# A change to a kernel

A Trainium2 kernel in raw Bass. Each change is traced through the code before it is run; then its result is given, and at the end why.

## The inputs

From the reference program:

~~~python
D_MODEL = 1024
BATCH = 1
SEQ = 128
DEPTH = 1
DEC_BATCH = 1
DEC_SEQ = 512
PAST_LEN = 128
GRID_W = 64
HEAD_DIM = 64
N_HEADS = 8
N_KV_HEADS = 2
ATTN_W = N_HEADS * HEAD_DIM
KV_W = N_KV_HEADS * HEAD_DIM
D_CONV = D_MODEL // 2
MIX_W = ATTN_W + D_CONV
IN_W = ATTN_W + 2 * KV_W + 2 * D_CONV
CONV_WIDTH = 31
CONV_PAD = CONV_WIDTH // 2
Q_BLOCK = 128
ROPE_THETA = 10000.0
ROPE_AXIS_DIM = HEAD_DIM // 2
N_EXPERTS = 16
CAPACITY_FACTOR = 2
D_FF_EXPERT = 1024
EPS = 1e-6
kernel_name = "hybrid_dit_gqa_conformer_ecmoe_step"
_drawn_inputs = setup_inputs
def setup_inputs(seed: int = 0) -> dict:
    key = jax.random.key(seed)
    ks = jax.random.split(key, 24)
    f32 = jnp.float32
    nrm = lambda k, s, sc: jax.random.normal(k, s, f32) * sc
    gain = lambda k, s: 1.0 + 0.05 * jax.random.normal(k, s, f32)
    return {
        "x_prompt": nrm(ks[0], (BATCH, SEQ, D_MODEL), 1.0),
        "x_sample": nrm(ks[1], (DEC_BATCH, DEC_SEQ, D_MODEL), 1.0),
        "c": nrm(ks[2], (DEC_BATCH, D_MODEL), 1.0),
        "c_ctx": nrm(ks[3], (D_MODEL,), 1.0),
        "cache_k": nrm(ks[4], (DEC_BATCH, DEPTH, PAST_LEN, N_KV_HEADS, HEAD_DIM), 1.0),
        "cache_v": nrm(ks[5], (DEC_BATCH, DEPTH, PAST_LEN, N_KV_HEADS, HEAD_DIM), 1.0),
        "w_mod": nrm(ks[6], (DEPTH, D_MODEL, 6 * D_MODEL), 0.5 * D_MODEL ** -0.5),
        "b_mod": nrm(ks[7], (DEPTH, 6 * D_MODEL), 0.01),
        "g_pre_mix": gain(ks[8], (DEPTH, D_MODEL)),
        "g_post_mix": gain(ks[9], (DEPTH, D_MODEL)),
        "g_pre_ffn": gain(ks[10], (DEPTH, D_MODEL)),
        "g_post_ffn": gain(ks[11], (DEPTH, D_MODEL)),
        "w_in": nrm(ks[12], (DEPTH, D_MODEL, IN_W), D_MODEL ** -0.5),
        "q_norm": gain(ks[13], (DEPTH, HEAD_DIM)),
        "k_norm": gain(ks[14], (DEPTH, HEAD_DIM)),
        "conv_w": nrm(ks[15], (DEPTH, CONV_WIDTH, D_CONV), CONV_WIDTH ** -0.5),
        "conv_b": nrm(ks[16], (DEPTH, D_CONV), 0.01),
        "conv_ln_g": gain(ks[17], (DEPTH, D_CONV)),
        "conv_ln_b": nrm(ks[18], (DEPTH, D_CONV), 0.01),
        "w_out": nrm(ks[19], (DEPTH, MIX_W, D_MODEL), MIX_W ** -0.5),
        "w_router": nrm(ks[20], (DEPTH, D_MODEL, N_EXPERTS), D_MODEL ** -0.5),
        "w_gate": nrm(ks[21], (DEPTH, N_EXPERTS, D_MODEL, D_FF_EXPERT), D_MODEL ** -0.5),
        "w_up": nrm(ks[22], (DEPTH, N_EXPERTS, D_MODEL, D_FF_EXPERT), D_MODEL ** -0.5),
        "w_down": nrm(ks[23], (DEPTH, N_EXPERTS, D_FF_EXPERT, D_MODEL), D_FF_EXPERT ** -0.5),
    }
def setup_inputs(seed=0):
    import zlib
    import numpy as np
    out = dict(_drawn_inputs(seed))
    spreads = {}
    factors = {'g_post_ffn': 3.901, 'q_norm': 8.0, 'conv_b': 2.798, 'conv_ln_b': 2.85}
    for name, (base, spread) in spreads.items():
        noise = np.random.default_rng([zlib.crc32(name.encode()), seed]).standard_normal(out[name].shape)
        drawn = base * np.exp(spread * noise) if base else spread * noise
        out[name] = __import__('jax').numpy.asarray(drawn.astype(out[name].dtype))
    for name, factor in factors.items():
        out[name] = (out[name] * factor).astype(out[name].dtype)
    return out
~~~

## The kernel

This version passes the check below. Parts that the changes do not touch are left out, as marked.

~~~python
import numpy as np
import concourse.bass as bass
import concourse.mybir as mybir
P = 128
D = 1024
KC = D // P
NLAT, NCTX = 512, 128
NTOK = NLAT + NCTX
LT = NLAT // P
NT = NTOK // P
HD, NH, NKV = 64, 8, 2
AW, KVW, DC = NH * HD, NKV * HD, 512
CC = DC // P
CD = CC - 2
TAPS, PAD = 31, 15
NE, F = 16, 1024
CL, CP = 2 * NLAT // NE, 2 * NCTX // NE
CS = CL + CP
EPS = 1e-6
PRODS = 3
HALF = 512
MOD_CHUNKS = 6 * KC
RING = 8
PRE = 6
GROUP = 4
UNITS = 6
QR = 32
GS = -(-CS // QR)
CSP = GS * QR
QN = D // (GS + 1)
CU = PAD + NLAT + PAD + NCTX + PAD
CY = NLAT + PAD + NCTX
CTX_Y = NLAT + PAD
TILES = [4, 0, 1, 2, 3]
SCAT0 = 16 * NT
def tok(i):
    return slice(i * P, (i + 1) * P)
def ycols(i):
    return slice(CTX_Y, CTX_Y + P) if i == LT else slice(i * P, (i + 1) * P)
def build(nc, a, outs):
    F32, U32 = mybir.dt.float32, mybir.dt.uint32
    ALU, ACT, AX = mybir.AluOpType, mybir.ActivationFunctionType, mybir.AxisListType
    def sb(name, shape, dt=F32):
        return nc.alloc_sbuf_tensor(name, shape, dt)
    def sem(name):
        return nc.alloc_semaphore(name)
    ring = sb("ring", [P, RING, KC * HALF])
    scratch = ring[:, PRE:RING, :].rearrange("p s n -> p (s n)")
    xn = scratch[:, 0:NT * D].rearrange("p (t d) -> p t d", d=D)
    xjunk = scratch[:, NT * D:(NT + 1) * D]
    at = 0
# ... lines 52 to 66 left out
    kT = sb("kT", [P, NTOK + P])
# ... lines 68 to 80 left out
    mod = sb("mod", [P, MOD_CHUNKS, 2])
    a1 = sb("a1", [P, KC, 2])
    a2 = sb("a2", [P, KC, 2])
# ... lines 84 to 103 left out
    topv = sb("topv", [NE, CS])
    topi = sb("topi", [NE, CS], U32)
# ... lines 106 to 110 left out
    affT = kT[0:NE, 0:NTOK]
# ... lines 112 to 123 left out
    attnT = big[:, 4:8, :]
    flat = big[:].rearrange("p c n -> p (c n)")
    BUF = KC * CSP
    xT = [flat[:, i * BUF:(i + 1) * BUF].rearrange("p (c n) -> p c n", n=CSP) for i in range(2)]
# ... lines 128 to 130 left out
    a2x = flat[:, 5 * BUF:5 * BUF + KC * CS].rearrange("p (c n) -> p c n", n=CS)
    gq = flat[0:NE, 5 * BUF + KC * CS:5 * BUF + KC * CS + GS * P].rearrange("p (r n) -> p r n", n=P)
    assert 5 * BUF + KC * CS + GS * P <= KC * NTOK
    sh2x = v[:].rearrange("p t n -> p (t n)")[:, 0:KC * CS].rearrange("p (c n) -> p c n", n=CS)
# ... lines 135 to 138 left out
    ps = nc.alloc_psum_tensor("ps", [P, 8, 512], F32)
    def two(bank):
        return ps[:, bank:bank + 2, :].rearrange("p b n -> p (b n)")[:, 0:GS * QN]
    PCND = 0
    PB_MOD = 2 * KC
    PG = PB_MOD + MOD_CHUNKS
    PCB = PG + 4 * KC
    PLG, PLB, PROWS = PCB + CC, PCB + 2 * CC, PCB + 3 * CC
    table = nc.dram_tensor("norm_rows", [NTOK, D], F32).ap()
    accum = nc.dram_tensor("expert_sum", [NTOK, D], F32).ap()
# ... lines 149 to 152 left out
    def cols(w, c0, n):
        return w[:, c0:c0 + n].rearrange("(k p) n -> p k n", p=P)
# ... lines 155 to 160 left out
    U_GT, U_A, U_KV, U_Q, U_MOD, U_WO = 4, 5, 6, 7, 8, 16
    NPRE = len(pre_units)
    assert NPRE % PRE == 0
    def slot(s, n=HALF):
        return ring[:, s, 0:KC * (n if n < HALF else HALF)].rearrange("p (k n) -> p k n", n=n)
    landed = [sem(f"landed{s}") for s in range(RING)]
# ... lines 167 to 194 left out
    ln_mm, ln_cen, ln_sq_ok, ln_rs_ok, ln_yn, ln_th, conv_ok = (
        sem(n) for n in ("ln_mm", "ln_cen", "ln_sq_ok", "ln_rs_ok", "ln_yn", "ln_th", "conv_ok"))
# ... lines 197 to 199 left out
    x2T_mm, h2_act, h2_dve, rt_mm, rt_mx, rt_ex, aff_ok, affT_mm, affT_ok = (
        sem(n) for n in ("x2T_mm", "h2_act", "h2_dve", "rt_mm", "rt_mx", "rt_ex", "aff_ok", "affT_mm", "affT_ok"))
# ... lines 202 to 212 left out
    act_step, dve_step, zero_ok = sem("act_step"), sem("dve_step"), sem("zero_ok")
    def stepper(eng, s):
        count = [0]
        def step(ins):
            count[0] += 1
            ins.then_inc(s, 1)
            eng.wait_ge(s, count[0])
        return step
    heads = [(t, i, h) for t, i in enumerate(TILES) for h in range(NH)]
    NU = len(heads)
    BETWEEN = {9: "mod8", 11: "mod9", 13: "mod10", 15: "mod11", 27: "mean", 29: "var", 31: "rstd",
               34: "gain0", 35: "gain1"}
    CONV_AT = range(2, 26, 2)
    LN_SQ_AT = 28
    SILU_AT, GATE_AT = 33, 38
# ... lines 228 to 237 left out
    def _(sp):
        sp.dma_start(prow[0:KC, :], a["c"][0].rearrange("(c p) -> c p", p=P)).then_inc(cond_in, 16)
        sp.dma_start(prow[KC:2 * KC, :], a["c_ctx"].rearrange("(c p) -> c p", p=P)).then_inc(cond_in, 16)
        for n, src in enumerate(pre_units):
# ... lines 242 to 251 left out
            if n == PRE:
# ... lines 253 to 255 left out
                for h in range(NH + NKV):
                    src_ = a["q_norm" if h < NH else "k_norm"]
                    sp.dma_start(gain[:, h * HD:(h + 1) * HD], src_[0:1, :].to_broadcast([P, HD])).then_inc(tab_in, 16)
                sp.dma_start(wr[:], a["w_router"][0].rearrange("(k p) e -> p k e", p=P)).then_inc(wr_in, 16)
                sp.dma_start(pick2, a["pick2"]).then_inc(pick2_in, 16)
            if n >= PRE:
                sp.wait_ge(pre_used, n - PRE + 1)
            sp.dma_start(slot(n % PRE, src.shape[2]), src).then_inc(landed[n % PRE], 16)
        def unit(j, w, e, half):
            src = a[w][0, e].rearrange("(h k p) n -> h p k n", p=P, h=2)[half]
            sp.dma_start(slot(j % RING, D), src).then_inc(landed[j % RING], 16)
        for half in range(2):
            sp.wait_ge(units_used, half + 1)
            unit(half, "w_gate", 0, half)
        def group(b, last):
            for q in range(GROUP):
                e = b * GROUP + q
                n = 2 + UNITS * q
                for w, after in (("w_up", 0), ("w_gate", 1), ("w_down", 0)):
                    if after and last and q == GROUP - 1:
                        continue
                    for half in range(2):
                        sp.wait_ge(units_used, b * (GROUP * UNITS) + (n + 1))
                        unit(n, w, e + after, half)
                        n += 1
# ... lines 281 to 292 left out
    def _(pool):
        step = stepper(pool, pool_step)
# ... lines 295 to 298 left out
        def root(n, src, dst, scale, ready, value, done):
            pool.wait_ge(ready, value)
            tmp = ms[:, n[0]:n[1]]
            step(nc.gpsimd.tensor_scalar(tmp, src, scale, EPS, ALU.mult, ALU.add))
            nc.gpsimd.tensor_tensor(dst, tmp, nhalf[:].to_broadcast([P, n[1] - n[0]]), ALU.pow).then_inc(done, 1)
# ... lines 304 to 314 left out
        def conv(n):
            for k in range(taps[0], min(TAPS, taps[0] + n)):
                pool.wait_ge(prod_ok, k + 1)
                if k > 1:
                    pool.wait_ge(add_ok, k - 1)
                nc.gpsimd.tensor_tensor(y[:, CC - 1, :], y[:, CC - 1, :], taps_out[:, k % PRODS, :], ALU.add).then_inc(add_ok, 1)
            taps[0] = min(TAPS, taps[0] + n)
        taps2 = [1]
        def conv2(n):
            for k in range(taps2[0], min(TAPS, taps2[0] + n)):
                pool.wait_ge(prod2_ok, k + 1)
                if k > 1:
                    pool.wait_ge(add2_ok, k - 1)
                nc.gpsimd.tensor_tensor(y[:, CC - 2, :], y[:, CC - 2, :], taps_out2[:, k % PRODS, :], ALU.add).then_inc(add2_ok, 1)
            taps2[0] = min(TAPS, taps2[0] + n)
# ... lines 330 to 339 left out
        for t in range(NT):
# ... lines 341 to 345 left out
            if t == 3:
                pool.wait_ge(ln_ms, 1)
                nc.gpsimd.tensor_tensor(ln_rs[:], ln_m[:], nhalf[:].to_broadcast([P, NT]), ALU.pow).then_inc(ln_rs_ok, 1)
            pool.wait_ge(rowsum_ok, t + 1)
            if t >= 1:
# ... lines 351 to 353 left out
            nc.gpsimd.tensor_copy(rinv_rep.rearrange("p (h d) -> p h d", d=HD),
                                  rinv[:, t, :].unsqueeze(2).to_broadcast([P, NH, HD])).then_inc(rep_ok, 1)
        for t in range(NT):
            for n, ready, done in ((NT + t, oss_ok, ors_ok), (2 * NT + t, xss_ok, xrs_ok)):
# ... lines 358 to 360 left out
        def gather(q, value, gvalue, first):
            pool.wait_ge(picked, value)
            if not first:
                pool.wait_ge(xgT_mm, gvalue)
            pool.sem_inc(pool_turn, 1)
            nc.gpsimd.indirect_dma_start(
                out=xg[0:CS, q % 2, :], out_offset=None, in_=table,
                in_offset=bass.IndirectOffsetOnAxis(ap=idx_of[q][:, :1], axis=0)).then_inc(gathered[q % 2], 16)
# ... lines 369 to 371 left out
        gather(1, 2, 0, True)
        def group(b, last):
            for q in range(GROUP):
                e = b * GROUP + q
                if not (last and q >= 2):
                    gather((q + 2) % GROUP, e + 3, e + 1, False)
                pool.wait_ge(ye_act, e + 2)
                pool.wait_ge(ye_dve, e * GS + 2 * GS)
                pool.wait_ge(scattered, e * 16 + SCAT0)
                pool.sem_inc(pool_turn, 1)
                nc.gpsimd.indirect_dma_start(
                    out=accum, out_offset=bass.IndirectOffsetOnAxis(ap=idx_of[q][:, :1], axis=0),
                    in_=ys[:, q % 2, :], in_offset=None, compute_op=ALU.add).then_inc(scattered, 16)
# ... lines 385 to 394 left out
    def _(act):
        step = stepper(act, act_step)
# ... lines 397 to 399 left out
        nc.scalar.activation(cond_t[:], pcol[:, 0:2 * KC], ACT.Tanh, scale=0.5).then_inc(cond_tanh, 1)
        def mod_rows(m, bank, dst):
            act.wait_ge(mod_mm, m + 1)
            if m % 4 >= 2:
                act.wait_ge(modrow_mm, m - 1)
            nc.scalar.activation(dst[:, m % 2, :], ps[:, bank, :], ACT.Copy).then_inc(modrow_ok, 1)
        mod_rows(0, 2, modrow_a)
        mod_rows(1, 3, modrow_a)
# ... lines 408 to 414 left out
        for c in range(0, KC, 2):
            act.wait_ge(xT_mm, c + 1)
            nc.scalar.activation(big[:, c, 0:NLAT], ps[:, 4 + c % 4, :], ACT.Identity,
                                 scale=a1[:, c, 0:1], bias=mod[:, c, 0:1]).then_inc(hT_act, 1)
        act.wait_ge(xT_mm, KC + 1)
        for c in range(4):
            nc.scalar.activation(big[:, c, NLAT:NTOK], ps[:, 0, c * P:(c + 1) * P], ACT.Identity,
                                 scale=a1[:, c, 1:2], bias=mod[:, c, 1:2]).then_inc(hT_act, 1)
        for c in range(CC):
            act.wait_ge(glu_mm, c + 1)
# ... lines 425 to 430 left out
        def products(n):
            for k in range(taps[0], min(TAPS, taps[0] + n)):
                if k == 0:
                    nc.scalar.activation(y[:, c3, :], u[:, c3, 0:CY], ACT.Identity, scale=cw[:, 0, c3:c3 + 1],
                                         bias=pcol[:, PCB + c3:PCB + c3 + 1]).then_inc(prod_ok, 1)
                else:
                    if k > PRODS:
                        act.wait_ge(add_ok, k - PRODS)
                    nc.scalar.activation(taps_out[:, k % PRODS, :], u[:, c3, k:k + CY], ACT.Copy,
                                         scale=cw[:, k, c3:c3 + 1]).then_inc(prod_ok, 1)
            taps[0] = min(TAPS, taps[0] + n)
# ... lines 442 to 455 left out
        def copies(t):
# ... lines 457 to 463 left out
            nc.scalar.activation(qk[:, t % 2, 0:AW].rearrange("p (j g d) -> p g j d", g=2, d=HD),
                                 ps[:, 4 + t % 2, :].rearrange("p (g j d) -> p g j d", g=2, d=HD), ACT.Copy).then_inc(qkv_cp, 1)
            nc.scalar.activation(qk[:, t % 2, AW:NTOK], ps[:, 6 + t % 2, 0:KVW], ACT.Copy).then_inc(qkv_cp, 1)
            nc.scalar.activation(v[:, i if i < LT else NT, :], ps[:, 6 + t % 2, KVW:2 * KVW], ACT.Copy).then_inc(qkv_cp, 1)
            act.wait_ge(qkv_cp, 3 * t + 2)
# ... lines 469 to 471 left out
        def transposed(t):
            i = TILES[t]
            act.wait_ge(qkT_mm, 2 * (t + 1))
            nc.scalar.activation(qT[:, :, tok(i)], ps[:, t % 2, :].rearrange("p (j n) -> p j n", n=P), ACT.Copy).then_inc(qkT_cp, 1)
            at = NTOK if i == LT else i * P
            nc.scalar.activation(kT[:, at:at + P], ps[:, 2, 0:P], ACT.Copy).then_inc(qkT_cp, 1)
        for t in range(NT):
            products(4)
            copies(t)
            if t == 1:
                act.wait_ge(rope_ok, 1)
                act.dma_start(new_k[0, 0].rearrange("s h d -> s (h d)"), qk[:, 0, AW:NTOK]).then_inc(new_k_done, 16)
            products(2)
            if t >= 1:
# ... lines 486 to 492 left out
        def g_out(base, n, bank):
            act.wait_ge(g_mm, base + n + 1)
            nc.scalar.activation(gtile[:, n // 2, (n % 2) * 512:(n % 2 + 1) * 512], ps[:, bank, :], ACT.Copy).then_inc(g_ok, 1)
        def exp(n):
            t, i, h = heads[n]
            w = P if i == LT else NTOK
            act.wait_ge(max_ok, n + 1)
            if n < 2:
                act.wait_ge(conv_pool, 1)
            else:
                act.wait_ge(t_mm, n - 1)
            s = s_buf[n]
            step(nc.scalar.activation(prob[:, n % 2, 0:w], ps[:, s:s + 2, :].rearrange("p b n -> p (b n)")[:, 0:w],
                                      ACT.Exp, bias=nmax[:, n:n + 1], accum_out=rsum[:, n:n + 1]))
            act.sem_inc(exp_ok, 1)
        def first_four(n):
            w = P if heads[n][1] == LT else 512
            act.wait_ge(t_mm, n + 1)
            if n >= 4:
                act.wait_ge(pv_mm, (n - 4) // 2 + 1)
            elif n == 0:
                act.wait_ge(qkT_mm, 2 * NT)
            nc.scalar.activation(probT[:, n % 4, 0:w], ps[:, 4, 0:w], ACT.Copy).then_inc(pt_act, 1)
        def sums_out(t):
            act.wait_ge(rinvT_mm, t + 1)
            if t >= 1:
                act.wait_ge(o_norm, t)
            nc.scalar.activation(rinvT, ps[:, 7, :], ACT.Copy).then_inc(rinvT_ok, 1)
        for n in range(NU + 4):
# ... lines 522 to 532 left out
            if n == LN_SQ_AT:
                act.wait_ge(ln_cen, 2)
                nc.scalar.activation(ln_sq[:, :, 0:NLAT], y[:, :, 0:NLAT], ACT.Square).then_inc(ln_sq_ok, 1)
                nc.scalar.activation(ln_sq[:, :, NLAT:NTOK], y[:, :, CTX_Y:CY], ACT.Square).then_inc(ln_sq_ok, 1)
            c = n - SILU_AT
            if 0 <= c < CC:
# ... lines 539 to 547 left out
            if n >= NH + 1 and (n - 1) % NH == 0:
                sums_out((n - 1) // NH - 1)
        def squares(t):
            for half in range(2):
                act.wait_ge(out_mm, 2 * t + half + 1)
                if half == 0 and t >= 2:
                    act.wait_ge(table_in[t % 2], 16 * (t // 2))
                elif half == 0:
                    act.wait_ge(modrow_mm, 12)
                n = NT + t
                dst = (ss, ss2)[half][:, n:n + 1]
                step(nc.scalar.activation(rows[:, t % 2, half * HALF:(half + 1) * HALF], ps[:, 2 * (t % 2) + half, :],
                                          ACT.Square, scale=D ** -0.5, accum_out=dst))
                act.sem_inc(oss_ok, 1)
        def epilogue(t):
            i = TILES[t]
            n = 2 * NT + t
            for half in range(2):
                act.wait_ge(x1_ok, 2 * t + half + 1)
                dst = (ss, ss2)[half][:, n:n + 1]
                step(nc.scalar.activation(rows[:, t % 2, half * HALF:(half + 1) * HALF], x[:, i, half * HALF:(half + 1) * HALF],
                                          ACT.Square, scale=D ** -0.5, accum_out=dst))
                act.sem_inc(xss_ok, 1)
            act.wait_ge(x2T_mm, 2 * t + 1)
            nc.scalar.activation(big[:, 0:4, tok(i)], ps[:, 4, :].rearrange("p (c n) -> p c n", n=P), ACT.Copy).then_inc(h2_act, 1)
            act.wait_ge(xrs_ok, t + 1)
            nc.scalar.activation(rows[:, t % 2, :], x[:, i, :], ACT.Copy, scale=rs[:, n:n + 1]).then_inc(xn2_ok, 1)
            act.wait_ge(xn2_ok, t + 1)
            act.dma_start(table[tok(i), :], rows[:, t % 2, :]).then_inc(table_in[t % 2], 16)
            act.wait_ge(rt_mx, t + 1)
            step(nc.scalar.activation(rt_exp[:, t % 2, :], rlog[:, t % 2, :], ACT.Exp, bias=rt_max[:, t:t + 1],
                                      accum_out=rt_sum[:, t:t + 1]))
            act.sem_inc(rt_ex, 1)
# ... lines 581 to 588 left out
        nc_tanh()
        def group(b, last):
            for q in range(GROUP):
                e = b * GROUP + q
                end = last and q == GROUP - 1
                act.wait_ge(hidT_mm, e + 1)
                hp = ps[:, 6, :].rearrange("p (b n) -> p b n", n=P)
                nc.scalar.activation(hid[:, 0:4, :], hp[:, :, 0:CSP], ACT.Copy).then_inc(hidc_act, 1)
                nc.scalar.activation(hid[:, 6:8, 0:2 * QR].rearrange("p h (r t) -> p r h t", r=2),
                                     hp[:, :, CSP:P].rearrange("p (r h) t -> p r h t", r=2), ACT.Copy).then_inc(hidc_act, 1)
                if not end:
                    act.wait_ge(units_used, e * UNITS + (RING + 6))
# ... lines 601 to 603 left out
                act.wait_ge(scattered, e * 16 + (SCAT0 - 16))
                nc.scalar.activation(ys[:, q % 2, 0:GS * QN], two(4)[0:CS, :], ACT.Copy).then_inc(ye_act, 1)
        with act.Fori(0, NE // GROUP - 1) as b:
            group(b, False)
# ... lines 608 to 619 left out
    def _(pe):
        def used(ins, unit):
            ins.then_inc(units_used if unit >= NPRE - PRE else pre_used, 1)
        def wait_unit(n):
            pe.wait_ge(landed[n % PRE], 16 * (n // PRE + 1))
        def T(out, in_, k=P):
            return nc.tensor.transpose(out, in_, ident[0:k, 0:k])
# ... lines 627 to 629 left out
        def modulate(n, bank):
            unit = n if n < 4 else U_MOD + n - 4
            wait_unit(unit)
            w = slot(unit % PRE)
            for k in range(KC):
                q = 32 * (k % 4)
                ins = nc.tensor.matmul(ps[q:q + 32, bank, :], cond[:, k, :], w[:, k, :], start=(k < 4), stop=(k >= 4))
            ins.then_inc(mod_mm, 1)
            pe.wait_ge(mod_mm, n + 1)
            pe.sem_inc(units_used if unit >= NPRE - PRE else pre_used, 1)
        def mod_columns(n, bank, at, src):
            pe.wait_ge(modrow_ok, n + 1)
            for m in range(4):
                ins = nc.tensor.matmul(ps[:, bank, at + 2 * m:at + 2 * m + 2], src[:, n % 2, m * P:(m + 1) * P], sel[:],
                                       start=True, stop=True)
            ins.then_inc(modrow_mm, 1)
        def latent_xT(c):
            for i in range(LT):
                ins = T(ps[:, 4 + c % 4, tok(i)], xn[:, i, c * P:(c + 1) * P])
            ins.then_inc(xT_mm, 1)
# ... lines 650 to 676 left out
        for m in range(2 * CC):
            unit = U_GT + m // CC
            wait_unit(unit)
            if m >= CC:
                pe.wait_ge(gt_ok, 2 * (m - CC + 1))
# ... lines 682 to 717 left out
        def transpose_qk(t):
            pe.wait_ge(rope_ok, t + 1)
            if t >= 1:
                pe.wait_ge(qkT_cp, 2 * t)
            for j in range(4):
                ins = T(ps[:, t % 2, j * P:(j + 1) * P],
                        qk[:, t % 2, j * P:(j + 1) * P])
            ins.then_inc(qkT_mm, 1)
            T(ps[:, 2, 0:P], qk[:, t % 2, AW:NTOK]).then_inc(qkT_mm, 1)
        for t in range(NT):
            project(t)
# ... lines 729 to 737 left out
        def g_tile(layer, n, bank):
            g, half = n // 2, n % 2
            for c in range(4):
                col = gcol[:, layer, 4 * half + c, g:g + 1]
                ins = T(ps[:, bank, c * P:(c + 1) * P], col.to_broadcast([P, P]))
            ins.then_inc(g_mm, 1)
# ... lines 744 to 771 left out
        def scores(n):
            t, i, h = heads[n]
            free(n)
            s = s_buf[n]
            p0 = HD * (h // 4)
            q = qT[p0:p0 + HD, h % 4, tok(i)]
            if i == LT:
                nc.tensor.matmul(ps[:, s, 0:P], q, kT[p0:p0 + HD, NTOK:NTOK + P], start=True, stop=True).then_inc(s_mm, 1)
            else:
                nc.tensor.matmul(ps[:, s, :], q, kT[p0:p0 + HD, 0:512], start=True, stop=True)
                nc.tensor.matmul(ps[:, s + 1, 0:P], q, kT[p0:p0 + HD, 512:640], start=True, stop=True).then_inc(s_mm, 1)
        def between(what):
            free(what)
# ... lines 785 to 809 left out
        def after(what):
            if what.startswith("mod"):
                mod_columns(int(what[3:]), s_buf[what] + 1, 0, modrow_b)
        def transpose_p(n):
            pe.wait_ge(exp_ok, n + 1)
            if n > 0:
                pe.wait_ge(pt_act, n)
                if n_lat(n):
                    pe.wait_ge(pt_dve, n_lat(n))
            if heads[n][1] == LT:
                T(ps[:, 4, 0:P], prob[:, n % 2, 0:P]).then_inc(t_mm, 1)
                return
            for kc in range(NT):
                ins = T(ps[:, 4 + kc // 4, (kc % 4) * P:(kc % 4 + 1) * P], prob[:, n % 2, kc * P:(kc + 1) * P])
            ins.then_inc(t_mm, 1)
# ... lines 825 to 841 left out
        def transpose_sums(t):
            pe.wait_ge(rep_ok, t + 1)
            if t >= 1:
                pe.wait_ge(rinvT_ok, t)
            for j in range(4):
                ins = T(ps[:, 7, j * P:(j + 1) * P], rinv_rep[:, j * P:(j + 1) * P])
            ins.then_inc(rinvT_mm, 1)
        scores(0)
        for n in range(NU + 3):
            if n + 1 in BETWEEN:
                between(BETWEEN[n + 1])
            if n + 1 < NU:
                scores(n + 1)
            if n + 1 in BETWEEN:
                after(BETWEEN[n + 1])
            if n < NU:
                transpose_p(n)
            if n % 2 == 0 and 2 <= n <= NU:
                values(n // 2 - 1)
            if n >= NH and n % NH == 0:
                transpose_sums(n // NH - 1)
        def out_project(t):
            i = TILES[t]
            s = 2 * (t % 2)
            if t == 0:
                pe.wait_ge(exp_ok, NU)
                pe.wait_ge(o_norm, NT)
            for n in range(2):
                if t >= 2:
                    pe.wait_ge(x1_ok, 2 * (t - 2) + n + 1)
                unit = U_WO + n
                wait_unit(unit)
                w = slot(unit % PRE)
                for k in range(KC):
                    if t == 0 and n == 0 and k == 4:
                        pe.wait_ge(conv_ok, 1)
                    lhs = attnT[:, k, tok(i)] if k < 4 else y[:, k - 4, ycols(i)]
                    ins = nc.tensor.matmul(ps[:, s + n, :], lhs, w[:, k, :], start=(k == 0), stop=(k == KC - 1))
                ins.then_inc(out_mm, 1)
                if t == NT - 1:
                    pe.wait_ge(out_mm, 2 * t + n + 1)
                    pe.sem_inc(units_used, 1 + n * (RING - PRE))
        def route(t):
            i = TILES[t]
            g = 1 if i == LT else 0
            for half in range(2):
                pe.wait_ge(x1_ok, 2 * t + half + 1)
                if t >= 1:
                    pe.wait_ge(h2_act if half == 0 else h2_dve, t)
                elif half == 0:
                    pe.wait_ge(pt_act, NU)
                    pe.wait_ge(pt_dve, NU - NH)
                for c in range(4):
                    ins = T(ps[:, 4 + half, c * P:(c + 1) * P], x[:, i, half * HALF + c * P:half * HALF + (c + 1) * P])
                ins.then_inc(x2T_mm, 1)
            if t == 0:
                pe.wait_ge(wra_ok, 1)
            else:
                pe.wait_ge(rt_mx, t)
            for k in range(KC):
                if k == 0:
                    pe.wait_ge(h2_act, t + 1)
                if k == 4:
                    pe.wait_ge(h2_dve, t + 1)
                ins = nc.tensor.matmul(ps[:, 6, 0:NE], big[:, k, tok(i)], wra[:, g, k, :], start=(k == 0), stop=(k == KC - 1))
            ins.then_inc(rt_mm, 1)
        def transpose_aff(t):
            pe.wait_ge(aff_ok, t + 1)
            if t >= 1:
                pe.wait_ge(affT_ok, t)
            else:
                pe.wait_ge(rinvT_ok, NT)
            T(ps[0:NE, 7, 0:P], aff[:, t % 2, :]).then_inc(affT_mm, 1)
        for t in range(NT):
            out_project(t)
            if t >= 1:
                route(t - 1)
                if t >= 2:
                    transpose_aff(t - 2)
        route(NT - 1)
        transpose_aff(NT - 2)
        transpose_aff(NT - 1)
        pe.wait_ge(h2_act, NT)
        pe.wait_ge(h2_dve, NT)
        for n in range(4):
            g_tile(1, n, 2 + n)
        pe.wait_ge(top_ok, 1)
        T(ps[0:CS, 7, 0:NE], topf[:], NE).then_inc(topT_mm, 1)
        pe.wait_ge(top_ok, 2)
        for r in range(GS):
            ins = T(ps[:, 6, r * NE:(r + 1) * NE], gq[:, r, :], NE)
        ins.then_inc(topT_mm, 1)
        def product(x_, w, half, bank):
            out = two(bank)
            for k in range(4):
                c = 4 * half + k
                for qd, g, lo, n in ((3, 0, 0, QN), (0, 0, 0, 2 * QN), (1, 1, 0, 2 * QN), (3, 1, QN, QN), (2, 2, 0, 2 * QN),
                                     (0, 0, 2 * QN, QN), (3, 2, 2 * QN, QN), (1, 1, 2 * QN, QN), (2, 2, 2 * QN, QN)):
                    src = w[:, k, GS * QN:D] if qd == GS else w[:, k, lo:lo + n]
                    ins = nc.tensor.matmul(out[qd * QR:(qd + 1) * QR, lo:lo + n], x_[:, c, g * QR:(g + 1) * QR], src,
                                           start=(c == 0 and lo % HALF == 0), stop=(c == KC - 1 and not (qd == GS and lo == 0)))
            ins.then_inc(units_used, 1)
        def transpose_x(q, value):
            pe.wait_ge(gathered[q % 2], value)
            for c in range(KC):
                ins = T(ps[:, 6 + c // 4, (c % 4) * CS:(c % 4 + 1) * CS], xg[0:CS, q % 2, c * P:(c + 1) * P], CS)
            ins.then_inc(xgT_mm, 1)
# ... lines 949 to 952 left out
        for half in range(2):
            pe.wait_ge(landed[half], 16 * (NPRE // PRE + 1))
            product(xT[0], slot(half, D), half, 0)
        def group(b, last):
            for q in range(GROUP):
                e = b * GROUP + q
                def unit(n):
                    j = 2 + UNITS * q + n
                    uses = NPRE // PRE if j % RING < PRE else 0
                    pe.wait_ge(landed[j % RING], b * (16 * GROUP * UNITS // RING) + 16 * (uses + j // RING + 1))
                    return slot(j % RING, D)
# ... lines 964 to 988 left out
    def _(dve):
        V = nc.vector
        step = stepper(dve, dve_step)
# ... lines 992 to 1006 left out
        def both(ap):
            return ap.unsqueeze(2).to_broadcast([P, ap.shape[1], 2])
# ... lines 1009 to 1021 left out
        V.tensor_scalar(cw[:].rearrange("p t c -> p (t c)"), ps[:, 3, 0:TAPS * CC], 0.5, None, ALU.mult).then_inc(pcols, 1)
        V.tensor_copy(kT[:, NLAT:NTOK], ps[:, 3, P:2 * P]).then_inc(pcols, 1)
        for c in range(CC):
            dve.wait_ge(glu_mm, CC + c + 1)
# ... lines 1026 to 1033 left out
        def conv(n):
            for k in range(taps[0], min(TAPS, taps[0] + n)):
                for c in range(CD):
                    if k == 0:
                        V.tensor_scalar(y[:, c, :], u[:, c, 0:CY], cw[:, 0, c:c + 1], pcol[:, PCB + c:PCB + c + 1],
                                        ALU.mult, ALU.add).then_inc(conv_dve_step, 1)
                    else:
                        dve.wait_ge(conv_dve_step, CD * (k - 1) + c + 1)
                        V.scalar_tensor_tensor(y[:, c, :], u[:, c, k:k + CY], cw[:, k, c:c + 1], y[:, c, :],
                                               ALU.mult, ALU.add).then_inc(conv_dve_step, 1)
            taps[0] = min(TAPS, taps[0] + n)
# ... lines 1045 to 1048 left out
        NHH = NH + NKV
# ... lines 1050 to 1079 left out
        def head_max(n):
            w = P if heads[n][1] == LT else NTOK
            dve.wait_ge(s_mm, n + 1)
            s = s_buf[n]
            V.tensor_reduce(nmax[:, n:n + 1], ps[:, s:s + 2, :].rearrange("p b n -> p (b n)")[:, 0:w], AX.X, ALU.max,
                            negate=True).then_inc(max_ok, 1)
        def fifth(n):
            if heads[n][1] == LT:
                return
            dve.wait_ge(t_mm, n + 1)
            dve.wait_ge(pv_mm, (n - 4) // 2 + 1)
            V.tensor_copy(probT[:, n % 4, 512:640], ps[:, 5, 0:P]).then_inc(pt_dve, 1)
        def row_sums(t):
            dve.wait_ge(exp_ok, NH * (t + 1))
            V.reciprocal(rinv[:, t, :], rsum[:, t * NH:(t + 1) * NH]).then_inc(rowsum_ok, 1)
        def normalise(t):
            i = TILES[t]
            dve.wait_ge(pv_mm, 4 * (t + 1))
            dve.wait_ge(rinvT_ok, t + 1)
            V.tensor_tensor(attnT[:, :, tok(i)], ps[:, 6, :].rearrange("p (j n) -> p j n", n=P),
                            rinvT.rearrange("p (j n) -> p j n", n=P), ALU.mult).then_inc(o_norm, 1)
        def between(what):
# ... lines 1102 to 1107 left out
            elif what == "mean":
                dve.wait_ge(ln_mm, 1)
                V.tensor_tensor(y[:, :, 0:NLAT], y[:, :, 0:NLAT],
                                ps[:, s, :].unsqueeze(1).to_broadcast([P, CC, NLAT]), ALU.subtract).then_inc(ln_cen, 1)
                V.tensor_tensor(y[:, :, CTX_Y:CY], y[:, :, CTX_Y:CY],
                                ps[:, s + 1, 0:P].unsqueeze(1).to_broadcast([P, CC, NCTX]), ALU.subtract).then_inc(ln_cen, 1)
            elif what == "var":
                dve.wait_ge(ln_mm, 2)
                V.tensor_scalar(ln_m[:], ps[:, s, 0:NT], EPS, None, ALU.add).then_inc(ln_ms, 1)
            elif what == "rstd":
                dve.wait_ge(ln_mm, 3)
                V.tensor_tensor(y[:, :, 0:NLAT], y[:, :, 0:NLAT],
                                ps[:, s, :].unsqueeze(1).to_broadcast([P, CC, NLAT]), ALU.mult).then_inc(ln_yn, 1)
                V.tensor_tensor(y[:, :, CTX_Y:CY], y[:, :, CTX_Y:CY],
                                ps[:, s + 1, 0:P].unsqueeze(1).to_broadcast([P, CC, NCTX]), ALU.mult).then_inc(ln_yn, 1)
        head_max(0)
        for n in range(NU + 3):
# ... lines 1125 to 1136 left out
            if n + 1 == GATE_AT:
                dve.wait_ge(ln_th, CC)
                V.scalar_tensor_tensor(y[:], ln_tanh, 1.0, y[:], ALU.add, ALU.mult).then_inc(conv_ok, 1)
            if n < NU:
                fifth(n)
            if n % NH == NH - 1 and n < NU:
                row_sums(n // NH)
            if n > NH and (n - 1) % NH == 0:
                normalise((n - 1) // NH - 1)
            if n == 17:
                dve.wait_ge(mod_raw, 4)
                step(V.scalar_tensor_tensor(a2[:], mod[:, 32:40, :], 1.0, both(pcol[:, PG + 2 * KC:PG + 3 * KC]), ALU.add, ALU.mult))
                step(V.tensor_tensor(gcol[:, 1], mod[:, 40:48, :], both(pcol[:, PG + 3 * KC:PG + 4 * KC]), ALU.mult))
                for g in range(2):
                    step(V.tensor_tensor(wra[:, g], wr[:], a2[:, :, g:g + 1].to_broadcast([P, KC, NE]), ALU.mult))
                dve.sem_inc(wra_ok, 1)
        def epilogue(t):
            i = TILES[t]
            g = 1 if i == LT else 0
            dve.wait_ge(ors_ok, t + 1)
            if t == 0:
                dve.wait_ge(g_ok, 4)
            for half in range(2):
                cs = slice(half * HALF, (half + 1) * HALF)
                step(V.scalar_tensor_tensor(rows[:, t % 2, cs], ps[:, 2 * (t % 2) + half, :], rs[:, NT + t:NT + t + 1],
                                            gtile[:, g, cs], ALU.mult, ALU.mult))
                V.tensor_tensor(x[:, i, cs], x[:, i, cs], rows[:, t % 2, cs], ALU.add).then_inc(x1_ok, 1)
        def h2(t):
            i = TILES[t]
            g = 1 if i == LT else 0
            dve.wait_ge(x2T_mm, 2 * t + 2)
            V.tensor_copy(big[:, 4:8, tok(i)], ps[:, 5, :].rearrange("p (c n) -> p c n", n=P)).then_inc(h2_dve, 1)
            dve.wait_ge(rt_mm, t + 1)
            dve.wait_ge(xrs_ok, t + 1)
            if t >= 2:
                dve.wait_ge(rt_ex, t - 1)
            step(V.scalar_tensor_tensor(rlog[:, t % 2, :], ps[:, 6, 0:NE], rs[:, 2 * NT + t:2 * NT + t + 1], rbias[:, g, :],
                                        ALU.mult, ALU.add))
            V.tensor_reduce(rt_max[:, t:t + 1], rlog[:, t % 2, :], AX.X, ALU.max, negate=True).then_inc(rt_mx, 1)
            dve.wait_ge(rt_ex, t + 1)
            step(V.reciprocal(rt_inv[:, t:t + 1], rt_sum[:, t:t + 1]))
            if t >= 2:
                dve.wait_ge(affT_mm, t - 1)
            V.tensor_scalar(aff[:, t % 2, :], rt_exp[:, t % 2, :], rt_inv[:, t:t + 1], None, ALU.mult).then_inc(aff_ok, 1)
        def aff_out(t):
            dve.wait_ge(affT_mm, t + 1)
            V.tensor_copy(affT[:, tok(TILES[t])], ps[0:NE, 7, 0:P]).then_inc(affT_ok, 1)
        def top(cols_, at, rounds, tiles):
            dve.wait_ge(affT_ok, tiles)
            w = affT[:, cols_]
            for r in range(rounds):
                o = slice(at + 8 * r, at + 8 * r + 8)
                step(V.max(topv[:, o], w))
                step(V.max_index(topi[:, o], topv[:, o], w))
                if r < rounds - 1:
                    step(V.match_replace(w, topv[:, o], w, -1.0))
        for t in range(NT):
            epilogue(t)
            h2(t)
            if t >= 1:
                aff_out(t - 1)
            if t == 2:
                top(slice(NLAT, NTOK), CL, CP // 8, 1)
        aff_out(NT - 1)
        dve.wait_ge(rt_mm, NT)
        for buf in xT:
            V.memset(buf[:, :, CS:CSP], 0.0)
        V.memset(gq, 0.0)
        for dst, src in ((a2x, a2[:]), (sh2x, mod[:, 24:32, :])):
            step(V.tensor_copy(dst[:, :, 0:CL], src[:, :, 0:1].to_broadcast([P, KC, CL])))
            step(V.tensor_copy(dst[:, :, CL:CS], src[:, :, 1:2].to_broadcast([P, KC, CP])))
        top(slice(0, NLAT), 0, CL // 8, NT)
        step(V.tensor_copy(topf[:, 0:CL], topi[:, 0:CL]))
        step(V.tensor_scalar(topf[:, CL:CS], topi[:, CL:CS], float(NLAT), None, ALU.add))
        dve.sem_inc(top_ok, 1)
        step(V.tensor_copy(gq[:, :, 0:CS], topv[:].unsqueeze(1).to_broadcast([NE, GS, CS])))
        for r in range(GS):
            n = min(QR, CS - r * QR)
            step(V.tensor_copy(gq[:, r, GS * QR:GS * QR + n], topv[:, r * QR:r * QR + n]))
        dve.sem_inc(top_ok, 1)
        dve.wait_ge(topT_mm, 1)
        step(V.tensor_copy(idxT[:], ps[0:CS, 7, 0:NE]))
        def pick_tokens(e, q):
            V.tensor_copy(idx_of[q][:], idxT[:, bass.ds(e, 1)]).then_inc(picked, 1)
        def pick_gates(e, q):
            V.tensor_copy(gate_of[:, q, :].unsqueeze(2), gate3[:, :, bass.ds(e, 1)]).then_inc(gate_at, 1)
        def columns(q, value):
            dve.wait_ge(xgT_mm, value)
            for j in range(2):
                src = ps[:, 6 + j, 0:4 * CS].rearrange("p (c n) -> p c n", n=CS)
                V.tensor_tensor(xT[q % 2][:, 4 * j:4 * j + 4, 0:CS], src, a2x[:, 4 * j:4 * j + 4, :], ALU.mult).then_inc(mul_ok, 1)
            for j in range(2):
                dve.wait_ge(mul_ok, value * 2 + (j - 1))
                V.tensor_tensor(xT[q % 2][:, 4 * j:4 * j + 4, 0:CS], xT[q % 2][:, 4 * j:4 * j + 4, 0:CS],
                                sh2x[:, 4 * j:4 * j + 4, :], ALU.add).then_inc(xTe_ok, 1)
        pick_tokens(0, 0)
        pick_tokens(1, 1)
        dve.wait_ge(topT_mm, 2)
        step(V.tensor_scalar(gate3[:].rearrange("p r e -> p (r e)"), ps[:, 6, 0:GS * NE], 0.5, None, ALU.mult))
        dve.sem_inc(slots_ok, 1)
        pick_gates(0, 0)
        pick_gates(1, 1)
        dve.sem_inc(ye_dve, GS)
        columns(0, 1)
        def silu(value):
            dve.wait_ge(th_ok, value)
            V.scalar_tensor_tensor(act_g, tanh_g, 1.0, two(0), ALU.add, ALU.mult).then_inc(silu_ok, 1)
        silu(1)
        def group(b, last):
            for q in range(GROUP):
                e = b * GROUP + q
                end = last and q == GROUP - 1
                if not (last and q >= 2):
                    dve.wait_ge(scattered, e * 16 + (SCAT0 - 16))
                    pick_tokens(e + 2, (q + 2) % GROUP)
                    pick_gates(e + 2, (q + 2) % GROUP)
                if not end:
                    columns((q + 1) % GROUP, e + 2)
# ... lines 1255 to 1262 left out
                hp = ps[:, 7, 0:2 * P].rearrange("p (b n) -> p b n", n=P)
                V.tensor_copy(hid[:, 4:6, :], hp[:, :, 0:CSP]).then_inc(hidc_dve, 1)
                V.tensor_copy(hid[:, 6:8, 2 * QR:CSP], hp[:, :, CSP:P]).then_inc(hidc_dve, 1)
                if not end:
                    silu(e + 2)
# ... lines 1268 to 1284 left out
_INS = ['x_prompt', 'x_sample', 'c', 'c_ctx', 'cache_k', 'cache_v', 'w_mod', 'b_mod', 'g_pre_mix', 'g_post_mix',
        'g_pre_ffn', 'g_post_ffn', 'w_in', 'q_norm', 'k_norm', 'conv_w', 'conv_b', 'conv_ln_g', 'conv_ln_b',
        'w_out', 'w_router', 'w_gate', 'w_up', 'w_down']
_OUTS = [(1, NCTX, D), (1, NLAT, D), (1, 1, NCTX, NKV, HD), (1, 1, NCTX, NKV, HD)]
# ... lines 1289 to 1295 left out
        at = axis * 2 * half
# ... lines 1297 to 1305 left out
def kernel(**inputs):
    import concourse.bacc as bacc
    from concourse.bass_utils import run_bass_kernel_spmd
    nc = bacc.Bacc("TRN2", target_bir_lowering=False, num_devices=1)
    arrays, aps = {}, {}
    for name, value in [(n, np.ascontiguousarray(inputs[n])) for n in _INS] + list(_constants().items()):
        arrays[f"in_{name}"] = value
        aps[name] = nc.dram_tensor(f"in_{name}", value.shape, mybir.dt.from_np(value.dtype), kind="ExternalInput").ap()
    outs = [nc.dram_tensor(f"out_{i}", shape, mybir.dt.float32, kind="ExternalOutput").ap() for i, shape in enumerate(_OUTS)]
    build(nc, aps, outs)
    r = run_bass_kernel_spmd(nc, [arrays], core_ids=[0])
    return tuple(r.results[0][f"out_{i}"] for i in range(len(_OUTS)))
~~~

## The check

Each version is built for the chip and then run in the instruction-level simulator with its race detector on. The run must end, and the outputs must be finite and agree with the reference within bounds. A version can fail by a data race, a semaphore race, a deadlock, NaN or inf, wrong values, a read of memory that it has not written, or a refusal by the build. The simulator fills memory that was never written with NaN and refuses most reads of bytes that still belong to an earlier tile.

## Change 1, to the kernel above

~~~diff
--- before.py
+++ after.py
@@ -32,6 +32,7 @@
 CY = NLAT + PAD + NCTX
 CTX_Y = NLAT + PAD
 TILES = [4, 0, 1, 2, 3]
+OUT_TILES = [0, 1, 2, 3, 4]
 SCAT0 = 16 * NT
 def tok(i):
     return slice(i * P, (i + 1) * P)
@@ -560,7 +561,7 @@
                                           ACT.Square, scale=D ** -0.5, accum_out=dst))
                 act.sem_inc(oss_ok, 1)
         def epilogue(t):
-            i = TILES[t]
+            i = OUT_TILES[t]
             n = 2 * NT + t
             for half in range(2):
                 act.wait_ge(x1_ok, 2 * t + half + 1)
@@ -861,28 +862,33 @@
             if n >= NH and n % NH == 0:
                 transpose_sums(n // NH - 1)
         def out_project(t):
-            i = TILES[t]
-            s = 2 * (t % 2)
             if t == 0:
                 pe.wait_ge(exp_ok, NU)
                 pe.wait_ge(o_norm, NT)
             for n in range(2):
+                for quarter in range(2):
+                    out_quarter(t, n, quarter)
+        def out_quarter(t, n, quarter):
+            i = OUT_TILES[t]
+            s = 2 * (t % 2)
+            unit = U_WO + n
+            if quarter == 0:
                 if t >= 2:
                     pe.wait_ge(x1_ok, 2 * (t - 2) + n + 1)
-                unit = U_WO + n
                 wait_unit(unit)
-                w = slot(unit % PRE)
-                for k in range(KC):
-                    if t == 0 and n == 0 and k == 4:
-                        pe.wait_ge(conv_ok, 1)
-                    lhs = attnT[:, k, tok(i)] if k < 4 else y[:, k - 4, ycols(i)]
-                    ins = nc.tensor.matmul(ps[:, s + n, :], lhs, w[:, k, :], start=(k == 0), stop=(k == KC - 1))
+            elif t == 0 and n == 0:
+                pe.wait_ge(conv_ok, 1)
+            w = slot(unit % PRE)
+            for k in range(4 * quarter, 4 * quarter + 4):
+                lhs = attnT[:, k, tok(i)] if k < 4 else y[:, k - 4, ycols(i)]
+                ins = nc.tensor.matmul(ps[:, s + n, :], lhs, w[:, k, :], start=(k == 0), stop=(k == KC - 1))
+            if quarter == 1:
                 ins.then_inc(out_mm, 1)
                 if t == NT - 1:
                     pe.wait_ge(out_mm, 2 * t + n + 1)
                     pe.sem_inc(units_used, 1 + n * (RING - PRE))
         def route(t):
-            i = TILES[t]
+            i = OUT_TILES[t]
             g = 1 if i == LT else 0
             for half in range(2):
                 pe.wait_ge(x1_ok, 2 * t + half + 1)
@@ -912,15 +918,22 @@
             else:
                 pe.wait_ge(rinvT_ok, NT)
             T(ps[0:NE, 7, 0:P], aff[:, t % 2, :]).then_inc(affT_mm, 1)
-        for t in range(NT):
+        for t in range(NT - 1):
             out_project(t)
             if t >= 1:
                 route(t - 1)
                 if t >= 2:
                     transpose_aff(t - 2)
-        route(NT - 1)
-        transpose_aff(NT - 2)
-        transpose_aff(NT - 1)
+        last = NT - 1
+        out_quarter(last, 0, 0)
+        out_quarter(last, 0, 1)
+        route(last - 1)
+        transpose_aff(last - 2)
+        out_quarter(last, 1, 0)
+        transpose_aff(last - 1)
+        out_quarter(last, 1, 1)
+        route(last)
+        transpose_aff(last)
         pe.wait_ge(h2_act, NT)
         pe.wait_ge(h2_dve, NT)
         for n in range(4):
@@ -1151,7 +1164,7 @@
                     step(V.tensor_tensor(wra[:, g], wr[:], a2[:, :, g:g + 1].to_broadcast([P, KC, NE]), ALU.mult))
                 dve.sem_inc(wra_ok, 1)
         def epilogue(t):
-            i = TILES[t]
+            i = OUT_TILES[t]
             g = 1 if i == LT else 0
             dve.wait_ge(ors_ok, t + 1)
             if t == 0:
@@ -1162,7 +1175,10 @@
                                             gtile[:, g, cs], ALU.mult, ALU.mult))
                 V.tensor_tensor(x[:, i, cs], x[:, i, cs], rows[:, t % 2, cs], ALU.add).then_inc(x1_ok, 1)
         def h2(t):
-            i = TILES[t]
+            logits(t)
+            affinities(t)
+        def logits(t):
+            i = OUT_TILES[t]
             g = 1 if i == LT else 0
             dve.wait_ge(x2T_mm, 2 * t + 2)
             V.tensor_copy(big[:, 4:8, tok(i)], ps[:, 5, :].rearrange("p (c n) -> p c n", n=P)).then_inc(h2_dve, 1)
@@ -1173,6 +1189,7 @@
             step(V.scalar_tensor_tensor(rlog[:, t % 2, :], ps[:, 6, 0:NE], rs[:, 2 * NT + t:2 * NT + t + 1], rbias[:, g, :],
                                         ALU.mult, ALU.add))
             V.tensor_reduce(rt_max[:, t:t + 1], rlog[:, t % 2, :], AX.X, ALU.max, negate=True).then_inc(rt_mx, 1)
+        def affinities(t):
             dve.wait_ge(rt_ex, t + 1)
             step(V.reciprocal(rt_inv[:, t:t + 1], rt_sum[:, t:t + 1]))
             if t >= 2:
@@ -1180,32 +1197,34 @@
             V.tensor_scalar(aff[:, t % 2, :], rt_exp[:, t % 2, :], rt_inv[:, t:t + 1], None, ALU.mult).then_inc(aff_ok, 1)
         def aff_out(t):
             dve.wait_ge(affT_mm, t + 1)
-            V.tensor_copy(affT[:, tok(TILES[t])], ps[0:NE, 7, 0:P]).then_inc(affT_ok, 1)
-        def top(cols_, at, rounds, tiles):
-            dve.wait_ge(affT_ok, tiles)
+            V.tensor_copy(affT[:, tok(OUT_TILES[t])], ps[0:NE, 7, 0:P]).then_inc(affT_ok, 1)
+        def top(cols_, at, r, rounds):
             w = affT[:, cols_]
-            for r in range(rounds):
-                o = slice(at + 8 * r, at + 8 * r + 8)
-                step(V.max(topv[:, o], w))
-                step(V.max_index(topi[:, o], topv[:, o], w))
-                if r < rounds - 1:
-                    step(V.match_replace(w, topv[:, o], w, -1.0))
-        for t in range(NT):
+            o = slice(at + 8 * r, at + 8 * r + 8)
+            step(V.max(topv[:, o], w))
+            step(V.max_index(topi[:, o], topv[:, o], w))
+            if r < rounds - 1:
+                step(V.match_replace(w, topv[:, o], w, -1.0))
+        for t in range(NT - 1):
             epilogue(t)
             h2(t)
             if t >= 1:
                 aff_out(t - 1)
-            if t == 2:
-                top(slice(NLAT, NTOK), CL, CP // 8, 1)
+        aff_out(NT - 2)
+        dve.wait_ge(affT_ok, NT - 1)
+        for r in range(CL // 8):
+            if r == 2:
+                epilogue(NT - 1)
+            if r == 5:
+                logits(NT - 1)
+            if r == 6:
+                affinities(NT - 1)
+            top(slice(0, NLAT), 0, r, CL // 8)
         aff_out(NT - 1)
-        dve.wait_ge(rt_mm, NT)
-        for buf in xT:
-            V.memset(buf[:, :, CS:CSP], 0.0)
-        V.memset(gq, 0.0)
-        for dst, src in ((a2x, a2[:]), (sh2x, mod[:, 24:32, :])):
-            step(V.tensor_copy(dst[:, :, 0:CL], src[:, :, 0:1].to_broadcast([P, KC, CL])))
-            step(V.tensor_copy(dst[:, :, CL:CS], src[:, :, 1:2].to_broadcast([P, KC, CP])))
-        top(slice(0, NLAT), 0, CL // 8, NT)
+        dve.wait_ge(affT_ok, NT)
+        for r in range(CP // 8):
+            top(slice(NLAT, NTOK), CL, r, CP // 8)
+        step(V.memset(gq, 0.0))
         step(V.tensor_copy(topf[:, 0:CL], topi[:, 0:CL]))
         step(V.tensor_scalar(topf[:, CL:CS], topi[:, CL:CS], float(NLAT), None, ALU.add))
         dve.sem_inc(top_ok, 1)
@@ -1236,6 +1255,12 @@
         dve.sem_inc(slots_ok, 1)
         pick_gates(0, 0)
         pick_gates(1, 1)
+        dve.wait_ge(rt_mm, NT)
+        for buf in xT:
+            V.memset(buf[:, :, CS:CSP], 0.0)
+        for dst, src in ((a2x, a2[:]), (sh2x, mod[:, 24:32, :])):
+            step(V.tensor_copy(dst[:, :, 0:CL], src[:, :, 0:1].to_broadcast([P, KC, CL])))
+            step(V.tensor_copy(dst[:, :, CL:CS], src[:, :, 1:2].to_broadcast([P, KC, CP])))
         dve.sem_inc(ye_dve, GS)
         columns(0, 1)
         def silu(value):
~~~

### Trace

1. Diff, in order.
   - Adds `OUT_TILES = [0,1,2,3,4]`.
   - ACT `epilogue` takes `i` from it: `x`, `big[:, 0:4]`, `table` rows.
   - PE `out_project` splits into `out_quarter(t, n, quarter)`: banks `s+n`, `out_mm`, `conv_ok`, `units_used`.
   - PE `route` index changes.
   - The PE tail places `transpose_aff(3)` between the two halves of tile 4's second group.
   - DVE `epilogue` index changes; `h2` splits into `logits` and `affinities`; `aff_out` index changes.
   - `top` does one round per call and no longer waits for `affT_ok`.
   - The latent rounds interleave with tile 4; context rounds come last.
   - `memset(gq)` moves later and is stepped.
   - The `xT` pad memsets and `a2x`/`sh2x` fills move after `pick_gates(1, 1)`.

2. Index agreement. The output phase uses `i` in `out_quarter`, `route`, both `epilogue`s, `logits` and `aff_out`; all six use `OUT_TILES`. Slots keyed by `t` (`rs`, `rows`, `rt_max`, `rt_sum`) stay keyed by `t`. `g = 1 if i == LT` now gives 1 only at t=4. `heads`, `transposed` and `normalise` keep `TILES`, and t=0 of `out_project` waits `exp_ok NU` and `o_norm NT`, so every `attnT` tile exists. `epilogue(0)` reads `gtile[:, 0]` after `g_ok 4`, which covers all four pieces. `wra_ok` comes after both `g` trips. `rbias` is filled in unseen code.

3. Accumulation groups. t=0, n=0, quarter 0: k=0..3 into bank 0, start at k=0. Quarter 1: wait `conv_ok 1`, k=4..7, stop at 7, `out_mm`=1. Middle, t=2: s=0, waits `x1_ok 1` and `2`, so banks 0 and 1 have been read. Last, t=4, n=1: bank 1 opens in quarter 0, then `T(ps[0:NE, 7, 0:P]...)` runs, then k=4..7 continue. Does the transpose clear bank 1's written bits? The Trainium skill's PSUM page confines a clear to the bank containing the output; here that is bank 7. The sum survives.

4. Deadlock question at `transpose_aff(3)`: `out_mm` 10 now follows it. It waits `aff_ok 4`, hence `affinities(3)`, `rt_ex 4`, and the Exp in ACT `epilogue(3)`. That needs `x1_ok 8`, `x2T_mm 7`, `xrs_ok 4`, `rt_mx 4`. `route(3)` precedes on PE and needs `h2_act 4` and `h2_dve 4`, obtainable from tile 3. None needs `out_mm` 10 by itself.
   The exception would be ACT queueing `squares(4)` ahead of `epilogue(3)`: `squares(4)` half 1 waits `out_mm 10`. The calling loop lies in lines 581 to 588, left out and untouched. The printed bodies work with `squares(t); epilogue(t)`, and Pool's printed pairing is oss t, then xss t. Neither proves the order. No printed line produces a cycle; this remains the main uncertainty.

5. DVE against PE at the tail, assuming the paired order. DVE: `epilogue(3)`, `logits(3)`, `affinities(3)`, `aff_out(2)`, `aff_out(3)`, rounds 0,1, `epilogue(4)`, rounds 2,3,4, `logits(4)`, round 5, `affinities(4)`, rounds 6,7, `aff_out(4)`.
   - PE quarters (4,0,*) wait `x1_ok 5`, given by DVE `epilogue(2)`.
   - `transpose_aff(2)` waits `aff_ok 3` and `affT_ok 2`; both precede.
   - `transpose_aff(3)` waits `affT_ok 3` from `aff_out(2)`, which waits only `affT_mm 3`.
   - `epilogue(4)` waits `ors_ok 5`, hence `out_mm 10`, issued after `transpose_aff(3)`; that needs nothing from DVE beyond `aff_out(2)`.
   - `route(4)` waits `x1_ok 9, 10`, `rt_mx 4`, `h2_* 4`; `logits(4)` answers.
   - `transpose_aff(4)` waits `aff_ok 5` and `affT_ok 4`; `aff_out(4)` waits `affT_mm 5`.
   Every wait has an earlier producer.

6. Double-buffered small tiles. `affinities(4)` writes `aff[:, 0]` after `affT_mm 3`, when `transpose_aff(2)` has read it. `rlog[:, 0]` at t=4 waits `rt_ex 3`. `rt_exp[:, 0]` is rewritten after `rt_mx 5`, signalled after `affinities(2)` in DVE's strict FIFO. Bank 6 is rewritten after `rt_mx 4`. Bank 7 alternates through `affT_ok` and `affT_mm`. No PE write meets a DVE read in one bank.

7. Selection. `affT` columns 0:512 hold tiles 0..3 after `wait_ge(affT_ok, NT - 1)` = 4. Round r writes `topv[8r:8r+8]`, r=0..7; replacement happens for r<7. Does the late `aff_out(4)` disturb this? It writes columns 512:640, disjoint. `wait_ge(affT_ok, NT)` = 5 precedes context rounds 0,1 on columns 64:80 of `topv`; replacement occurs only at r=0. Every max, index and replace is stepped, so same-engine reads of fresh results are waited for. The removed `affT_ok` waits are replaced by these two.

8. `gq` memset. CS=80, GS=3, CSP=96, BUF=768. `gq` is flat 4480:4864, which is `big[0:16, 7, 0:384]`. It is now before the printed `rt_mm NT` wait. Can a route matmul still be reading? `logits(4)` has already executed `dve.wait_ge(rt_mm, t + 1)` = 5, so all five routes finished. The memset is stepped before the gate copies.

9. Moved fills. `xT` pads lie in flat 0:1536, `a2x` in 3840:4480, `sh2x` in `v`. They now follow `picked` 2 and `slots_ok`. Could another engine use those bytes in the new interval? Data written before the old point and read later would already have been destroyed by the old fills; data written into `a2x` or `sh2x` between old and new points would have destroyed fills needed by `columns`. The passing placement therefore makes a live alias in that interval unlikely. Sources `a2` and `mod` have their own allocations. `a2x`/`sh2x` fills are stepped, and pad memsets are issued ahead of those stepped instructions. `columns(0, 1)` follows and supplies `xTe_ok`. The PE wait before `product` is in 949 to 952, left out; its producer still comes after the pads. `ye_dve` also stays after the fills.

10. Ring release. Unit 16 gives `units_used` +1 after `out_mm 9`; unit 17 gives +3 after `out_mm 10`. SP reaches slots 6 and 7 only at counts 7 and 8, so after unit 17. Slot 4 needs 5 and slot 5 needs 6; their output weights have been consumed. The later release delays loads but frees nothing earlier relative to its last PE read.

11. Final PSUM reuse. `g_tile(1)` takes banks 2..5: `x1_ok 8` closed banks 2,3, and `h2_act`/`h2_dve` NT close 4,5. Product banks 0,1 were closed by `x1_ok 10` in `route(4)`. `table_in` still receives three DMAs for parity 0 and two for parity 1, so full totals stay 48 and 32. The layer-1 `gtile` overwrite comes from ACT and DVE's last old read is signalled by `x1_ok 10`, for which ACT `epilogue(4)` waits. New operands keep their engines, memories and shapes.

12. Weighing. No certain fault appears. The riskiest new access is the `gq` overwrite of `big`, closed by `rt_mm` 5 in `logits(4)`. The riskiest ordering is `transpose_aff(3)` before `out_mm` 10, harmless when ACT finishes `epilogue(3)` before `squares(4)`; a hang is the leading alternative if the unseen loop prefetches squares. The forecast is a pass.

Verdict before the run: it passes the check (chance of passing: 80 in 100).

### Result

The version passed the check.

## Why change 1 passed

A near version failed with a data race:

~~~text
RaceCondition: Single-core race (core 0)
READ(kT) without proper synchronization with prior op WRITE(kT) which is DVE instruction #269, but this READ is only synchronized with DVE instructions through #268.
Prior Instruction I-5847 : DVE TensorCopy wait:S[affT_mm]>=4 out=[dt.float32@kT_set+384:[[768, 16], [1, 128]]] in=[dt.float32@ps_set+3584:[[4096, 16], [1, 128]]]  update:S[affT_ok]++1
Current Instruction I-5848 : DVE Max out=[dt.float32@topv_set:[[80, 16], [1, 8]]] in=[dt.float32@kT_set:[[768, 16], [1, 512]]]  update:S[dve_step]++1
~~~

From that version to this one:

~~~diff
--- before.py
+++ after.py
@@ -1212,4 +1212,5 @@
                 aff_out(t - 1)
         aff_out(NT - 2)
+        dve.wait_ge(affT_ok, NT - 1)
         for r in range(CL // 8):
             if r == 2:
@@ -1221,7 +1222,8 @@
             top(slice(0, NLAT), 0, r, CL // 8)
         aff_out(NT - 1)
+        dve.wait_ge(affT_ok, NT)
         for r in range(CP // 8):
             top(slice(NLAT, NTOK), CL, r, CP // 8)
-        V.memset(gq, 0.0)
+        step(V.memset(gq, 0.0))
         step(V.tensor_copy(topf[:, 0:CL], topi[:, 0:CL]))
         step(V.tensor_scalar(topf[:, CL:CS], topi[:, CL:CS], float(NLAT), None, ALU.add))
~~~

The place most easily broken is the `affT` read after the write. `aff_out(3)` copies bank 7 into `affT[:, tok(OUT_TILES[t])]`, columns 384 to 511. The next DVE instruction is `V.max` over columns 0 to 511. In the kernel before the change, `dve.wait_ge(affT_ok, tiles)` at the head of `top` protected that read. The change drops it from `top` and puts `dve.wait_ge(affT_ok, NT - 1)` before the latent rounds and `dve.wait_ge(affT_ok, NT)` before the context rounds.

The near version lacks both waits. Its message names the pair: I-5847 writes `kT_set+384` under `affT_mm>=4`, and I-5848, the Max, reads 512 columns of `kT_set`, synchronized only through DVE #268 while the write is #269. `affT` is a view of `kT`. The first added wait, for 4, closes exactly this pair. The second, for 5, covers the same hazard after `aff_out(NT - 1)`; no run shows its removal alone.

The rule comes from the message, and the Trainium skill's VectorE page agrees: the drain does not make a same-engine read-after-write safe. That page measured a tail just written being read stale. The stepped `V.memset(gq, 0.0)` is not named by any message; two stepped `topf` writes already stand between it and the `gq` copy.

On a chip. No chip run of this version is shown, and a pass in the simulator leaves that open.

The trace in hindsight. The forecast was right. Step 7 decided it: it finds both `affT_ok` waits, 4 and 5, and says they replace the removed ones, though step 12 ranks the `gq` overwrite as the riskiest access instead. Recounted: `gq` at 4480 to 4864, `aff_out(3)` at column 384, `units_used` 5 then 8, `x1_ok` 5 and 6 for tile 4. Step 4 left open whether `squares(4)` is queued before `epilogue(3)` in left-out lines; the pass settles that no hang occurs in the simulator. Steps 4 and 5 rest on that loop, step 9 on the left-out wait ahead of `product`, and step 2 leaves the filling of `rbias` unseen.

To carry over. When a helper that began with a semaphore wait is split so its body can be interleaved on VectorE, check that each first read of freshly written SBUF still follows a wait that covers that write, or an explicit drain, even when writer and reader are neighbours on the same engine.
